# A change to a kernel

A Trainium2 kernel in Tile. Each change is traced through the code before it is run; then its result is given, and at the end why.

## The inputs

From the reference program:

~~~python
D_MODEL = 1024
BATCH = 1
SEQ = 1024
DEPTH = 1
HEAD_DIM = 64
ATTN_WIDTH = D_MODEL // 2
N_ATTN_HEADS = ATTN_WIDTH // HEAD_DIM
N_KV_HEADS = 2
GQA_GROUP = N_ATTN_HEADS // N_KV_HEADS
KV_WIDTH = N_KV_HEADS * HEAD_DIM
N_BRANCH = 3
MLP_WIDTH = D_MODEL - ATTN_WIDTH
MLP_GROUP_DIM = 64
N_MLP_GROUPS = MLP_WIDTH // MLP_GROUP_DIM
MIX_WIDTH = ATTN_WIDTH + MLP_WIDTH
IN_SIZES = (ATTN_WIDTH, KV_WIDTH, KV_WIDTH, KV_WIDTH, KV_WIDTH, KV_WIDTH, KV_WIDTH,
            N_BRANCH * N_ATTN_HEADS, MLP_WIDTH, MLP_WIDTH)
IN_WIDTH = sum(IN_SIZES)
CMP_LEN = 32
CMP_STRIDE = 16
CMP_HIDDEN = 256
SLC_LEN = 64
SLC_TOPK = 16
WINDOW = 512
QBLK = 64
CHUNK = 128
D_FF = -(-8 * D_MODEL // (3 * 256)) * 256
ALPHA = (2.0 * DEPTH) ** 0.25
BETA = (8.0 * DEPTH) ** -0.25
LN_EPS = 1e-5
NEG = -1e30
FORCED_SCORE = 1e6
kernel_name = "hymba_nsa_gmlp_deepnorm_adaln"
_first_inputs = setup_inputs
_narrow_inputs = setup_inputs
~~~

The reference program's inputs, by name, type and shape:

~~~text
x: float32 [1, 1024, 1024]
c: float32 [1, 1024]
w_ada: float32 [1, 1024, 6144]
b_ada: float32 [1, 6144]
w_in: float32 [1, 1024, 2328]
cmp_pos: float32 [1, 2, 32, 64]
cmp_w1: float32 [1, 2, 2048, 256]
cmp_w2: float32 [1, 2, 256, 64]
vn_g: float32 [1, 512]
vn_b: float32 [1, 512]
w_s: float32 [1, 8, 128, 128]
b_s: float32 [1, 8, 128]
out_g: float32 [1, 1024]
w_o: float32 [1, 1024, 1024]
ln1_g: float32 [1, 1024]
ln1_b: float32 [1, 1024]
w1: float32 [1, 1024, 2816]
w3: float32 [1, 1024, 2816]
w2: float32 [1, 2816, 1024]
ln2_g: float32 [1, 1024]
ln2_b: float32 [1, 1024]
~~~

## The kernel

This version passes the check below. Parts that the changes do not touch are left out, as marked.

~~~python
from contextlib import ExitStack
import concourse.bass as bass
import concourse.tile as tile
from concourse import mybir
from concourse.masks import make_identity
from concourse._compat import with_exitstack
F32 = mybir.dt.float32
F32R = mybir.dt.float32r
AF = mybir.ActivationFunctionType
ALU = mybir.AluOpType
AX = mybir.AxisListType.X
PSUM = bass.MemoryType.PSUM
S = 1024
D = 1024
NT = 8
NK = 8
NH = 8
# ... lines 18 to 22 left out
SLOPE = [2.0 ** -(h + 1) for h in range(NH)]
OFF = {"q": 0, "kc": 512, "vc": 640, "ksl": 768, "vsl": 896, "kwn": 1024, "vwn": 1152, "gt": 1280, "u": 1304, "v": 1816}
def f(ap):
    return ap.bitcast(F32)
@with_exitstack
def hymba_kernel(ctx, tc, x, c, w_ada, b_ada, w_in, cmp_pos, cmp_w1, cmp_w2, vn_g, vn_b, w_s, b_s,
# ... lines 29 to 31 left out
    w_ada, w_in, w_o, w1, w3, w2 = w_ada[0], w_in[0], w_o[0], w1[0], w3[0], w2[0]
    dma = nc.sync.dma_start
    def dump(name, ap):
        if dbg is not None and name in dbg:
            dma(dbg[name], ap)
    cst = ctx.enter_context(tc.tile_pool(name="cst", bufs=1))
    blk = ctx.enter_context(tc.tile_pool(name="blk", bufs=1))
    sml = ctx.enter_context(tc.tile_pool(name="sml", bufs=2))
    pss = ctx.enter_context(tc.tile_pool(name="pss", bufs=2, space=PSUM))
    psg = ctx.enter_context(tc.tile_pool(name="psg", bufs=4, space=PSUM))
    NB = 39
    NR = 5
    marks = []
    def mark(ins):
        marks.append(ins.ins)
    def load(o, i, la=4):
        d = dma(o, i)
        if len(marks) >= la:
            tc.add_manual_dep(d.ins, marks[-la].name,
                              mybir.DependencyInfo(mybir.DependencyClass.NoSync, mybir.DependencyReason.DATA), reason="pace")
        return d
    def RAW(nm="raw"):
        cnt[0] += 1
        return blk.tile([128, 1024], F32, tag="raw", name=f"{nm}{cnt[0]}", bufs=NR)
    cnt = [0]
    def B(shape=(128, 1024), dt=F32, nm="b"):
        cnt[0] += 1
        return blk.tile(list(shape), dt, tag="b", name=f"{nm}{cnt[0]}", bufs=NB)
    def H2(dt=F32, tag="h2", bufs=4):
        tag, bufs = ("pt", 4) if tag[:2] == "pt" else ("h2", 4)
        cnt[0] += 1
        return sml.tile([128, 512], dt, tag=tag, name=f"{tag}{cnt[0]}", bufs=bufs)
    def G(nm="g"):
        cnt[0] += 1
        return psg.tile([128, 512], F32, tag="g", name=f"{nm}{cnt[0]}", bufs=3)
    def mm3(o, lh, rh, start, stop, mk=True):
        nc.tensor.matmul(o, lh[0], rh[0], start=start, stop=False)
        nc.tensor.matmul(o, lh[0], rh[1], start=False, stop=False)
        r = nc.tensor.matmul(o, lh[1], rh[0], start=False, stop=stop)
        if stop and mk:
            mark(r)
    def rnd(e, o, i):
        if e == "A":
            nc.scalar.activation(o, i, AF.Copy)
        elif e == "P":
            nc.gpsimd.tensor_scalar(o, i, 1.0, 0.0, ALU.mult, ALU.add)
        else:
            nc.vector.tensor_copy(o, i)
    def sub(e, o, i, h):
        (nc.gpsimd if e == "P" else nc.vector).tensor_tensor(o, i, f(h), ALU.subtract)
    ident = cst.tile([128, 128], F32, name="ident")
    make_identity(nc, ident)
    ones = cst.tile([128, 128], F32, name="ones")
    nc.vector.memset(ones, 1.0)
    mhalf = cst.tile([128, 1], F32, name="mhalf")
    nc.vector.memset(mhalf, -0.5)
    def rstd(o, v, n, scale):
        nc.vector.tensor_scalar(o, v, scale, EPS, ALU.mult, ALU.add)
        nc.gpsimd.tensor_tensor(o, o, mhalf.to_broadcast([128, n]), ALU.pow)
    rows = cst.tile([88, 128], F32, name="rows")
    dma(rows[0:8], c.rearrange("o (k p) -> (o k) p", p=128))
    dma(rows[8:56], b_ada.rearrange("o (k p) -> (o k) p", p=128))
    dma(rows[56:64], ln1_g.rearrange("o (k p) -> (o k) p", p=128))
# ... lines 95 to 112 stand in the diff
    nc.vector.tensor_copy(cols, pc[:, 0:88])
    bcol, l1g, l1b, og, bs = cols[:, 8:56], cols[:, 56:64], cols[:, 64:72], cols[:, 72:80], cols[:, 80:88]
    cact = cst.tile([128, 8], F32, name="cact")
# ... lines 116 to 171 stand in the diff
            raw = RAW()
            for (s0, s1, d0) in j0:
                load(raw[:, :per * n].rearrange("p (k n) -> p k n", n=n)[:, :m, d0:d0 + s1 - s0],
                    src[k0 * 128:(k0 + m) * 128, s0:s1].rearrange("(k p) n -> p k n", p=128))
            h, l = B(dt=F32R, nm="wH"), B(dt=F32R, nm="wL")
            rnd(eh, h[:, :m * n], raw[:, :m * n])
            sub(el, l[:, :m * n], raw[:, :m * n], h[:, :m * n])
            for i in range(m):
                res.append((h[:, i * n:(i + 1) * n], l[:, i * n:(i + 1) * n]))
        return res
    def proj_ts(t, w, n, o):
        sl = slice(t * 128, (t + 1) * 128)
        for k in range(NK):
            mm3(o, (hH[k][:, sl], hL[k][:, sl]), w[k], k == 0, k == NK - 1)
    def proj_ws(w, hf, o):
        cs = slice(hf * 512, hf * 512 + 512)
# ... lines 188 to 193 left out
    dma(vnb, vn_b[0:1].to_broadcast([128, 512]))
    def g64(ap):
        return ap.rearrange("p (g d) -> p g d", d=64)
    def bc64(ap, n):
        return ap.unsqueeze(2).to_broadcast([128, n, 64])
    ws_raw = B(nm="ws")
# ... lines 200 to 224 stand in the diff
        nc.vector.tensor_scalar(st[:, 0:8], st[:, 0:8], 1.0 / 64, None, ALU.mult)
        nc.gpsimd.tensor_tensor(g64(gv), g64(gv), bc64(st[:, 0:8], 8), ALU.subtract)
        sq = H2(tag="sq", bufs=2)
        nc.scalar.activation(sq, gv, AF.Square)
        nc.vector.tensor_reduce(out=st[:, 8:16], in_=g64(sq), op=ALU.add, axis=AX)
        rstd(st[:, 8:16], st[:, 8:16], 8, 1.0 / 64)
# ... lines 231 to 239 stand in the diff
        if t % 2 == 0:
            yb = B(nm="ym")
            ym += [yb[:, 0:512], yb[:, 512:1024]]
            ym_blocks = yb
# ... lines 244 to 263 stand in the diff
        nc.scalar.activation(sq[:, :n * 64], y, AF.Square)
        nc.vector.tensor_reduce(out=st[:, 0:n], in_=g64(sq[:, :n * 64]), op=ALU.add, axis=AX)
        rstd(st[:, 0:n], st[:, 0:n], n, 1.0 / 64)
        e.tensor_tensor(g64(y), g64(y), bc64(st[:, 0:n], n), ALU.mult)
    for t in range(NT):
        st = sml.tile([128, 16], F32, name="st")
# ... lines 270 to 310 stand in the diff
    nc.vector.tensor_copy(posd[:, 0], posr)
    nc.vector.tensor_copy(posd[:, 1], posr)
    p = G("pp")
    nc.tensor.transpose(out=p[:, 0:64], in_=posd.rearrange("p a d -> p (a d)"), identity=ident[0:64, 0:64])
    posT = cst.tile([128, 64], F32, name="posT")
    nc.vector.tensor_copy(posT, p[:, 0:64])
    kcH = cst.tile([128, 2, 64], F32R, name="kcH")
    kcL = cst.tile([128, 2, 64], F32R, name="kcL")
    vcm = [cst.tile([128, 128], F32R, name=f"vcm{i}") for i in range(2)]
    for a in range(2):
        wk = split_w_ws(w_in, OFF["kc" if a == 0 else "vc"])
        kT = B(nm="kT")
        for hf in range(2):
# ... lines 324 to 329 stand in the diff
            nc.vector.memset(bv[:, :, :, 63:64], 0.0)
            for lp in range(2):
                for kv in range(2):
                    src = kT[kv * 64:kv * 64 + 64, :]
                    base = src[:, q * 16 + lp:q * 16 + lp + 1]
                    iv = bass.AP(tensor=base.tensor, offset=base.offset, ap=[list(base.ap[0]), [2, 8], [16, 63]])
                    pv = posT[kv * 64:kv * 64 + 64, a * 32 + q * 16 + lp:a * 32 + q * 16 + lp + 15:2]
# ... lines 337 to 339 left out
        for q in range(2):
# ... lines 341 to 343 left out
            for l4 in range(0, 8, 4):
                raw = RAW()
                r0 = (q * 8 + l4) * 128
                load(raw.rearrange("p (l n) -> p l n", l=4), cmp_w1[0, a, r0:r0 + 512].rearrange("(l p) n -> p l n", p=128))
                cH, cL = B(dt=F32R, nm="cH"), B(dt=F32R, nm="cL")
                rnd("P", cH, raw)
                sub("V", cL, raw, cH)
                for l in range(4):
                    s1 = slice((l4 + l) * 128, (l4 + l + 1) * 128)
# ... lines 353 to 370 stand in the diff
                nc.tensor.matmul(p[:, 0:128], w2d[:, i].rearrange("p a d -> p (a d)"), hT[:, i, :], start=(i == 0), stop=(i == 1))
            kf = kcH.rearrange("p v n -> p (v n)")
            rnd("A", kf, p[:, 0:128])
            sub("V", kcL.rearrange("p v n -> p (v n)"), p[:, 0:128], kf)
        else:
            for i in range(2):
                nc.tensor.matmul(p[:, 0:64], hT[:, i, :], w2a[:, i, :], start=(i == 0), stop=(i == 1))
            for kv in range(2):
                src = p[kv * 64:kv * 64 + 64, 0:64]
                for z in range(2):
                    d = vcm[kv][z * 64:z * 64 + 64]
                    rnd("A", d[:, 0:64], src)
                v0 = vcm[kv][kv * 64:kv * 64 + 64]
                for z in range(2):
                    sub("V", vcm[kv][z * 64:z * 64 + 64, 64:128], src, v0[:, 0:64])
# ... lines 386 to 407 stand in the diff
    gate = cst.tile([128, 8, 24], F32, name="gate")
    for t in range(NT):
        if t % 2 == 0:
            vb = B(dt=F32R, nm="V")
            V += [vb[:, 0:512], vb[:, 512:1024]]
        o = G("pvg")
        proj_ts(t, wvg, 280, o[:, 0:280])
        vv = V[t].rearrange("p (b z d) -> p b z d", b=4, z=2)
        ov = o[:, 0:256].rearrange("p (b d) -> p b d", d=64)
# ... lines 417 to 428 stand in the diff
        for a in range(2):
# ... lines 430 to 439 stand in the diff
            proj_ws(wq, hf, o)
            for a in range(2):
                h = pr + 4 * a
# ... lines 443 to 452 stand in the diff
    distw = dwc[:, 0:640]
    nc.gpsimd.affine_select(out=distm, in_=distm, pattern=[[-1, 1024]], compare_op=ALU.is_ge, fill=-BIG, base=896,
                            channel_multiplier=1)
    nc.gpsimd.affine_select(out=distw, in_=distm[:, 384:1024], pattern=[[1, 640]], compare_op=ALU.is_ge, fill=-BIG,
                            base=511 - 512, channel_multiplier=-1)
    distc = dwc[:, 640:760]
    nc.gpsimd.iota(distc, pattern=[[16, 120]], base=31 - 896, channel_multiplier=-1, allow_small_or_imprecise_dtypes=True)
    nc.gpsimd.affine_select(out=distc, in_=distc, pattern=[[-16, 120]], compare_op=ALU.is_ge, fill=-BIG, base=896 - 31,
                            channel_multiplier=1)
# ... lines 462 to 559 stand in the diff
    load(lag, ln1_g[0:1].to_broadcast([128, 1024]))
    nc.gpsimd.tensor_scalar(lag, lag, ALPHA, 0.0, ALU.mult, ALU.add)
    lab = B(nm="lab")
    load(lab, ln1_b[0:1].to_broadcast([128, 1024]))
    nc.gpsimd.tensor_scalar(lab, lab, ALPHA, 0.0, ALU.mult, ALU.add)
    def ln(r, z):
        st6 = sml.tile([128, 2, 6], F32, name="st6")
        mv = sml.tile([128, 4], F32, name="mv")
        for a in range(2):
            nc.vector.bn_stats(st6[:, a, :], r[:, a * 512:a * 512 + 512])
        nc.vector.bn_aggr(mv[:, 0:2], st6)
# ... lines 571 to 579 stand in the diff
            for j in range(4):
                nc.tensor.transpose(out=p[:, j * 128:(j + 1) * 128], in_=(ym[t] if a else Y[t])[:, j * 128:(j + 1) * 128],
                                    identity=ident)
            sl = slice(a * 512, a * 512 + 512)
            rnd("A", yH[:, sl], p)
# ... lines 585 to 587 left out
        for hf in range(2):
            o = G("pwo")
            cs = slice(hf * 512, hf * 512 + 512)
            for k in range(NK):
                ks = slice(k * 128, k * 128 + 128)
                mm3(o, (yH[:, ks], yL[:, ks]), (wo[k][0][:, cs], wo[k][1][:, cs]), k == 0, k == NK - 1)
# ... lines 594 to 606 stand in the diff
                    b1, b2 = B(dt=F32R, nm="h2H"), B(dt=F32R, nm="h2L")
                cs = slice((k % 2) * 512, (k % 2) * 512 + 512)
                h2H[hf, k], h2L[hf, k] = b1[:, cs], b2[:, cs]
                p = G("pz")
                for j in range(4):
                    nc.tensor.transpose(out=p[:, j * 128:(j + 1) * 128], in_=Z[hf * 4 + j][:, k * 128:(k + 1) * 128],
                                        identity=ident)
# ... lines 614 to 636 left out
    for g in range(NG):
        r1, r3 = load_up(w1, g), load_up(w3, g)
        acts = []
        for ff in range(2):
            s1 = split_up(r1, ff, "P")
# ... lines 642 to 648 stand in the diff
                    p = G("pf")
                    for k in range(NK):
                        ws = slice(k * 128, k * 128 + 128)
                        mm3(p, (w[0][:, ws], w[1][:, ws]), (h2H[hf, k], h2L[hf, k]), k == 0, k == NK - 1)
                    o.append(p)
                s = H2(tag="hf")
                nc.scalar.activation(s, o[0], AF.Silu)
                nc.vector.tensor_tensor(s, s, o[1], ALU.mult)
                rnd("P", aH[:, cs], s)
                sub("V", aL[:, cs], s, aH[:, cs])
        w2s = []
        for ff in range(2):
# ... lines 661 to 667 stand in the diff
            w2s.append((h, l))
        if g == NG - 1:
            l2g = B(nm="l2g")
            load(l2g, ln2_g[0:1].to_broadcast([128, 1024]))
            l2b = B(nm="l2b")
# ... lines 673 to 690 left out
def kernel(**inputs):
# ... lines 692 to 696 left out
    for name in _INS:
        a = _np.ascontiguousarray(inputs[name])
        arrays[f"in_{name}"] = a
        args.append(nc.dram_tensor(f"in_{name}", a.shape, mybir.dt.from_np(a.dtype), kind="ExternalInput").ap())
# ... lines 701 to 705 left out
~~~

## The check

Each version is built for the chip and then run in the instruction-level simulator with its race detector on. The run must end, and the outputs must be finite and agree with the reference within bounds. A version can fail by a data race, a semaphore race, a deadlock, NaN or inf, wrong values, a read of memory that it has not written, or a refusal by the build. The simulator fills memory that was never written with NaN and refuses most reads of bytes that still belong to an earlier tile. Tile gives a tile its slot at its first write; tiles of one tag take their slots in the order in which the code first writes them, while other ready work may be reordered; a deadlock over slots is found when the kernel is built. The race detector takes semaphore waits and drains, with what follows from them, as order. Queue order serves between TensorE's matmuls and transposes, except in the row-tile case below; on another engine it does not order a compute instruction's write after an earlier compute instruction's read, whatever the distance. It also counts as data races, when nothing orders them, two engines on one PSUM bank and 32-partition quadrant, reads included; two matmuls from different row tiles of one tiling mode into one bank and quadrant; and two Pool instructions in which different Q7 cores both read or both write the same 16 partitions, the cores being counted from each operand's start partition. A wait on an engine's compute instruction covers its earlier compute instructions. Most reads of SBUF or PSUM bytes last written under another tensor's name are refused, padding included.

## Change 1, to the kernel above

~~~diff
--- before.py
+++ after.py
@@ -95,18 +95,11 @@
     dma(rows[64:72], ln1_b.rearrange("o (k p) -> (o k) p", p=128))
     dma(rows[72:80], out_g.rearrange("o (k p) -> (o k) p", p=128))
     dma(rows[80:88], b_s[0])
-    wada = []
-    def load_ada(j0, hf, k):
-        t = RAW("ada")
-        load(t.rearrange("p (a n) -> p a n", a=2),
-            w_ada[k * 128:(k + 1) * 128, j0 * 1024:(j0 + 2) * 1024].rearrange("p (a n) -> p a n", a=2)[:, :, hf * 512:(hf + 1) * 512])
-        return t
     xt = []
-    for t in range(4):
+    def load_x(t):
         xb = B(nm="x")
         dma(xb, x[t * 128:(t + 1) * 128])
         xt.append(xb)
-    ada0 = [load_ada(0, 0, k) for k in range(NK)]
     pc = G("pc")
     nc.tensor.transpose(out=pc[:, 0:88], in_=rows, identity=ident[0:88, 0:88])
     cols = cst.tile([128, 88], F32, name="cols")
@@ -116,56 +109,84 @@
     nc.scalar.activation(cact, cols[:, 0:8], AF.Tanh, scale=0.5)
     nc.vector.scalar_tensor_tensor(cact, cact, 1.0, cols[:, 0:8], ALU.add, ALU.mult)
     nc.vector.tensor_scalar(cact, cact, 0.5, None, ALU.mult)
-    def ada_acc(tiles, acc):
-        for k in range(NK):
-            if k == 0:
-                nc.vector.tensor_scalar(acc, tiles[k], cact[:, 0:1], None, ALU.mult)
-            else:
-                nc.vector.scalar_tensor_tensor(acc, tiles[k], cact[:, k:k + 1], acc, ALU.mult, ALU.add)
     mod = cst.tile([128, 4, 8], F32, name="mod")
-    def ada_cols(acc, hf, m, j0):
-        p = G("pm")
+    def ada_fma(acc, w, k):
+        if k == 0:
+            nc.vector.tensor_scalar(acc, w, cact[:, 0:1], None, ALU.mult)
+        else:
+            nc.vector.scalar_tensor_tensor(acc, w, cact[:, k:k + 1], acc, ALU.mult, ALU.add)
+    def ada_cols(acc, m, j0, c0, n):
         for a in range(2):
-            for kk in range(4):
-                o = a * 4 + kk
-                nc.tensor.matmul(p[:, o:o + 1], acc[:, a * 512 + kk * 128:a * 512 + (kk + 1) * 128], ones[:, 0:1],
-                                 start=True, stop=True)
-        for a in range(2):
+            p = G("pm")
+            for i in range(n):
+                nc.tensor.transpose(out=p[:, i * 128:(i + 1) * 128], in_=acc[:, a, i * 128:(i + 1) * 128], identity=ident)
+            o = mod[:, m + a, c0:c0 + n]
+            nc.vector.tensor_reduce(out=o, in_=p[:, 0:n * 128].rearrange("p (i q) -> p i q", q=128), op=ALU.add, axis=AX)
             j = j0 + a
-            nc.vector.scalar_tensor_tensor(mod[:, m + a, hf * 4:hf * 4 + 4], p[:, a * 4:a * 4 + 4], float(a),
-                                           bcol[:, j * 8 + hf * 4:j * 8 + hf * 4 + 4], ALU.add, ALU.add)
-    acc0 = B(nm="acc")
-    ada_acc(ada0, acc0)
-    ada_cols(acc0, 0, 0, 0)
-    ada1 = [load_ada(0, 1, k) for k in range(NK)]
-    acc1 = B(nm="acc")
-    ada_acc(ada1, acc1)
-    ada_cols(acc1, 1, 0, 0)
-    for t in range(4, 8):
-        xb = B(nm="x")
-        dma(xb, x[t * 128:(t + 1) * 128])
-        xt.append(xb)
+            nc.vector.scalar_tensor_tensor(o, o, float(a), bcol[:, j * 8 + c0:j * 8 + c0 + n], ALU.add, ALU.add)
+    wvH, wvL = [], []
+    def load_wv(k2):
+        raw = RAW()
+        dma(raw.rearrange("p (k n) -> p k n", k=2),
+            w_in[k2 * 256:(k2 + 1) * 256, OFF["v"]:OFF["v"] + 512].rearrange("(k p) n -> p k n", p=128))
+        h, l = B(dt=F32R, nm="wH"), B(dt=F32R, nm="wL")
+        rnd("A", h, raw)
+        sub("V", l, raw, h)
+        for i in range(2):
+            wvH.append(h[:, i * 512:(i + 1) * 512])
+            wvL.append(l[:, i * 512:(i + 1) * 512])
+    adat = {}
+    def load_ada_q(q):
+        for k2 in range(4):
+            t = B(nm="ada")
+            for kk in range(2):
+                r0 = (k2 * 2 + kk) * 128
+                dma(t[:, kk * 512:(kk + 1) * 512].rearrange("p (a n) -> p a n", a=2),
+                    w_ada[r0:r0 + 128, 0:2048].rearrange("p (a n) -> p a n", a=2)[:, :, q * 256:(q + 1) * 256])
+            adat[q, k2] = t
     hH = [B(dt=F32R, nm="hH") for _ in range(NK)]
     hL = [B(dt=F32R, nm="hL") for _ in range(NK)]
-    for hf in range(2):
+    def make_h(k, hf):
         cs = slice(hf * 512, hf * 512 + 512)
+        p = G("pt")
+        for j in range(4):
+            nc.tensor.transpose(out=p[:, j * 128:(j + 1) * 128], in_=xt[hf * 4 + j][:, k * 128:(k + 1) * 128],
+                                identity=ident)
+        t = H2(tag="hf")
+        nc.scalar.activation(t, p, AF.Identity, scale=mod[:, 1, k:k + 1], bias=mod[:, 0, k:k + 1])
+        rnd("P", hH[k][:, cs], t)
+        sub("V", hL[k][:, cs], t, hH[k][:, cs])
+    load_ada_q(0)
+    for t in range(4):
+        load_x(t)
+    load_wv(0)
+    for q in range(1, 4):
+        load_ada_q(q)
+        load_wv(q)
+    for t in range(4, 8):
+        load_x(t)
+    acc4 = [pss.tile([128, 2, 512], F32, tag="s", name=f"pv0_{i}") for i in range(2)]
+    for q in range(4):
+        aq = H2(tag="aq")
         for k in range(NK):
-            p = G("pt")
-            for j in range(4):
-                nc.tensor.transpose(out=p[:, j * 128:(j + 1) * 128], in_=xt[hf * 4 + j][:, k * 128:(k + 1) * 128],
-                                    identity=ident)
-            t = H2(tag="hf")
-            nc.scalar.activation(t, p, AF.Identity, scale=mod[:, 1, k:k + 1], bias=mod[:, 0, k:k + 1])
-            rnd("P", hH[k][:, cs], t)
-            sub("V", hL[k][:, cs], t, hH[k][:, cs])
-    def split_w_ws(src, j0, eh="P", el="V"):
+            ada_fma(aq, adat[q, k // 2][:, (k % 2) * 512:(k % 2) * 512 + 512], k)
+        ada_cols(aq.rearrange("p (a n) -> p a n", a=2), 0, 0, q * 2, 2)
+        for k in (2 * q, 2 * q + 1):
+            make_h(k, 0)
+            for t in range(4):
+                sl = slice(t * 128, (t + 1) * 128)
+                mm3(acc4[t // 2][:, t % 2, :], (hH[k][:, sl], hL[k][:, sl]), (wvH[k], wvL[k]), k == 0, k == NK - 1)
+    for k in range(NK):
+        make_h(k, 1)
+    wv = list(zip(wvH, wvL))
+    def split_w_ws(src, j0, eh="A", el="V"):
         raw = RAW()
         load(raw.rearrange("p (k n) -> p k n", k=NK), src[:, j0:j0 + 128].rearrange("(k p) n -> p k n", p=128))
         h, l = B(dt=F32R, nm="wH"), B(dt=F32R, nm="wL")
         rnd(eh, h, raw)
         sub(el, l, raw, h)
         return h, l
-    def split_w_ts(src, j0, n, per, eh="P", el="V"):
+    def split_w_ts(src, j0, n, per, eh="A", el="V"):
         res = []
         for k0 in range(0, NK, per):
             m = min(per, NK - k0)
@@ -200,25 +221,70 @@
     dma(ws_raw.rearrange("p (g s) -> p g s", g=8), w_s[0].rearrange("g t s -> t g s"))
     nc.gpsimd.affine_select(out=ws_raw.rearrange("p (g s) -> p g s", g=8), in_=ws_raw.rearrange("p (g s) -> p g s", g=8),
                             pattern=[[0, 8], [-1, 128]], compare_op=ALU.is_ge, fill=0.0, base=0, channel_multiplier=1)
-    wsH, wsL = B(dt=F32R, nm="wsH"), B(dt=F32R, nm="wsL")
+    bg = []
+    def bgstep(n=1):
+        for _ in range(n):
+            if bg:
+                bg.pop(0)()
+    def ada_tiles(view, acc):
+        def one(k):
+            t = RAW("ada")
+            load(t.rearrange("p (a n) -> p a n", a=2), view[k * 128:(k + 1) * 128].rearrange("p (a n) -> p a n", a=2)
+                 if len(view.shape) == 2 else view[k * 128:(k + 1) * 128], 3)
+            ada_fma(acc(), t, k)
+        for k in range(NK):
+            bg.append(lambda k=k: one(k))
+    def lazy(nm):
+        c_ = []
+        def get():
+            if not c_:
+                c_.append(B(nm=nm))
+            return c_[0]
+        return get
+    rowt = {}
+    def ada_row(j, nm):
+        acc = lazy("acc")
+        ada_tiles(w_ada[:, j * 1024:(j + 1) * 1024], acc)
+        def fin():
+            br = RAW("br")
+            load(br[0:1], b_ada[0:1, j * 1024:(j + 1) * 1024])
+            nc.vector.tensor_tensor(acc()[0:1], acc()[0:1], br[0:1], ALU.add)
+            o = rowt[nm] = B(nm=nm)
+            for hf in range(2):
+                p = G("pr")
+                nc.tensor.matmul(p, ones, acc()[:, hf * 512:hf * 512 + 512], start=True, stop=True)
+                nc.vector.tensor_scalar(o[:, hf * 512:hf * 512 + 512], p, 1.0, None, ALU.add)
+        bg.append(fin)
+    ada_row(2, "g1r")
+    for hf in range(2):
+        acc_ = lazy("acc")
+        ada_tiles(w_ada[:, 3072:5120].rearrange("p (a n) -> p a n", a=2)[:, :, hf * 512:(hf + 1) * 512], acc_)
+        bg.append(lambda hf=hf, acc_=acc_: ada_cols(acc_().rearrange("p (a n) -> p a n", a=2), 2, 3, hf * 4, 4))
+    A2 = cst.tile([128, 8], F32, name="A2")
+    B2 = cst.tile([128, 8], F32, name="B2")
+    def fin_ab():
+        nc.vector.tensor_tensor(A2, l1g, mod[:, 3, :], ALU.mult)
+        nc.vector.tensor_tensor(B2, l1b, mod[:, 3, :], ALU.mult)
+        nc.vector.tensor_tensor(B2, B2, mod[:, 2, :], ALU.add)
+    bg.append(fin_ab)
+    ada_row(5, "g2r")
+    wsT = B(nm="wsT")
     for a in range(2):
         p = G("pws")
         for g in range(4):
             nc.tensor.transpose(out=p[:, g * 128:(g + 1) * 128], in_=ws_raw[:, (a * 4 + g) * 128:(a * 4 + g + 1) * 128],
                                 identity=ident)
-        sl = slice(a * 512, a * 512 + 512)
-        rnd("A", wsH[:, sl], p)
-        sub("V", wsL[:, sl], p, wsH[:, sl])
-    wv = split_w_ts(w_in, [(OFF["v"], OFF["v"] + 512, 0)], 512, 2)
-    vnH = [[None] * 2 for _ in range(2)]
-    vnL = [[None] * 2 for _ in range(2)]
+        rnd("A", wsT[:, a * 512:a * 512 + 512], p)
+    vn = [None] * 4
     for t in range(NT):
-        a, b = t // 4, t % 4
-        if b % 2 == 0:
-            vnH[a][b // 2], vnL[a][b // 2] = B(dt=F32R, nm="vnH"), B(dt=F32R, nm="vnL")
-        o = G("pv")
-        proj_ts(t, wv, 512, o)
-        gv = H2(tag="gv", bufs=2)
+        if t % 2 == 0:
+            vn[t // 2] = B(nm="vn")
+        gv = vn[t // 2][:, (t % 2) * 512:(t % 2) * 512 + 512]
+        if t < 4:
+            o = acc4[t // 2][:, t % 2, :]
+        else:
+            o = G("pv")
+            proj_ts(t, wv, 512, o)
         nc.scalar.activation(gv, o, AF.Gelu_apprx_tanh)
         st = sml.tile([128, 16], F32, name="st")
         nc.vector.tensor_reduce(out=st[:, 0:8], in_=g64(gv), op=ALU.add, axis=AX)
@@ -231,9 +297,7 @@
         nc.vector.tensor_tensor(g64(gv), g64(gv), bc64(st[:, 8:16], 8), ALU.mult)
         nc.gpsimd.tensor_tensor(gv, gv, vng, ALU.mult)
         nc.gpsimd.tensor_tensor(gv, gv, vnb, ALU.add)
-        sl = slice((b % 2) * 512, (b % 2) * 512 + 512)
-        rnd("A", vnH[a][b // 2][:, sl], gv)
-        sub("V", vnL[a][b // 2][:, sl], gv, vnH[a][b // 2][:, sl])
+        bgstep()
     wu = split_w_ts(w_in, [(OFF["u"], OFF["u"] + 512, 0)], 512, 2)
     ym = []
     for t in range(NT):
@@ -244,20 +308,18 @@
         o = G("pu")
         proj_ts(t, wu, 512, o)
         nc.scalar.activation(ym[t], o, AF.Gelu_apprx_tanh)
+        bgstep()
         if t % 2 == 0:
             continue
-        a, b2 = t // 4, (t % 4) // 2
-        vh, vl = vnH[a][b2], vnL[a][b2]
+        vv = vn[t // 2].rearrange("p (n g d) -> p n g d", n=2, d=64)
         for g in range(0, 8, 4):
-            o = pss.tile([128, 1024], F32, tag="s", name=f"psv{t}_{g}")
+            o = G("psv")
             for gg in range(4):
-                oo = o[:, gg * 256:gg * 256 + 128]
-                ws = slice((g + gg) * 128, (g + gg + 1) * 128)
-                pick = lambda v: v.rearrange("p (n g d) -> p n g d", n=2, d=64)[:, :, g + gg, :]
-                mm3(oo, (wsH[:, ws], wsL[:, ws]), (pick(vh), pick(vl)), True, True, False)
+                nc.tensor.matmul(o[:, gg * 128:(gg + 1) * 128], wsT[:, (g + gg) * 128:(g + gg + 1) * 128], vv[:, :, g + gg, :],
+                                 start=True, stop=True)
             for gg in range(4):
                 yv = ym_blocks.rearrange("p (n g d) -> p n g d", n=2, d=64)[:, :, g + gg, :]
-                nc.vector.scalar_tensor_tensor(yv, o[:, gg * 256:gg * 256 + 128].rearrange("p (n d) -> p n d", d=64),
+                nc.vector.scalar_tensor_tensor(yv, o[:, gg * 128:(gg + 1) * 128].rearrange("p (n d) -> p n d", d=64),
                                                bs[:, g + gg:g + gg + 1], yv, ALU.add, ALU.mult)
     def rms(y, n, st, e):
         sq = H2(tag="sq", bufs=2)
@@ -270,41 +332,6 @@
         rms(ym[t], 8, st, nc.gpsimd)
     for t in range(NT):
         dump(f"ym{t}", ym[t])
-    def ada_sec(j0):
-        accs = []
-        for hf in range(2):
-            acc = B(nm="acc")
-            ada_acc([load_ada(j0, hf, k) for k in range(NK)], acc)
-            accs.append(acc)
-        return accs
-    def load_ada1(j, k):
-        t = RAW("ada")
-        load(t, w_ada[k * 128:(k + 1) * 128, j * 1024:(j + 1) * 1024])
-        return t
-    def ada_row(j, o):
-        acc = B(nm="acc")
-        ada_acc([load_ada1(j, k) for k in range(NK)], acc)
-        br = RAW("br")
-        load(br[0:1], b_ada[0:1, j * 1024:(j + 1) * 1024])
-        nc.vector.tensor_tensor(acc[0:1], acc[0:1], br[0:1], ALU.add)
-        for hf in range(2):
-            p = G("pr")
-            nc.tensor.matmul(p, ones, acc[:, hf * 512:hf * 512 + 512], start=True, stop=True)
-            nc.vector.tensor_scalar(o[:, hf * 512:hf * 512 + 512], p, 1.0, None, ALU.add)
-    g1r = B(nm="g1r")
-    ada_row(2, g1r)
-    a34 = ada_sec(3)
-    for hf in range(2):
-        ada_cols(a34[hf], hf, 2, 3)
-    g2r = B(nm="g2r")
-    ada_row(5, g2r)
-    dump("mod", mod.rearrange("p a b -> p (a b)"))
-    dump("g1r", g1r)
-    A2 = cst.tile([128, 8], F32, name="A2")
-    B2 = cst.tile([128, 8], F32, name="B2")
-    nc.vector.tensor_tensor(A2, l1g, mod[:, 3, :], ALU.mult)
-    nc.vector.tensor_tensor(B2, l1b, mod[:, 3, :], ALU.mult)
-    nc.vector.tensor_tensor(B2, B2, mod[:, 2, :], ALU.add)
     posr = cst.tile([64, 64], F32, name="posr")
     dma(posr, cmp_pos[0].rearrange("a l d -> (a l) d"))
     posd = cst.tile([64, 2, 64], F32, name="posd")
@@ -324,6 +351,7 @@
             o = G("pk")
             proj_ws(wk, hf, o)
             rnd("A", kT[:, hf * 512:hf * 512 + 512], o)
+            bgstep()
         bb = [B(nm="blk") for _ in range(2)]
         for q in range(2):
             bv = bb[q].rearrange("p (l v n) -> p l v n", l=8, v=2)
@@ -353,18 +381,19 @@
                     s2 = slice(l * 256, (l + 1) * 256)
                     mm3(hid[:, 0:256], (bH[:, s1], bL[:, s1]), (cH[:, s2], cL[:, s2]),
                         q == 0 and l4 + l == 0, q == 1 and l4 + l == 7)
-        hs = sml.tile([128, 256], F32, name="hs", bufs=1)
+        cb = B(nm="cb")
+        hs = cb[:, 0:256]
         nc.scalar.activation(hs, hid[:, 0:256], AF.Gelu_apprx_tanh)
         p = G("ph")
         for i in range(2):
             nc.tensor.transpose(out=p[:, i * 128:(i + 1) * 128], in_=hs[:, i * 128:(i + 1) * 128], identity=ident)
-        hT = sml.tile([128, 2, 128], F32, name="hT", bufs=1)
-        nc.vector.tensor_copy(hT.rearrange("p a n -> p (a n)"), p[:, 0:256])
-        w2a = sml.tile([128, 2, 64], F32, name="w2a")
+        hT = cb[:, 256:512].rearrange("p (a n) -> p a n", a=2)
+        nc.vector.tensor_copy(cb[:, 256:512], p[:, 0:256])
+        w2a = cb[:, 512:640].rearrange("p (a d) -> p a d", a=2)
         dma(w2a, cmp_w2[0, a].rearrange("(i p) d -> p i d", p=128))
         p = G("pk2")
         if a == 0:
-            w2d = sml.tile([128, 2, 2, 64], F32, name="w2d")
+            w2d = cb[:, 640:896].rearrange("p (a z d) -> p a z d", a=2, z=2)
             for i in range(2):
                 nc.vector.tensor_copy(w2d[:, :, i, :], w2a)
             for i in range(2):
@@ -386,22 +415,23 @@
     dump("kcH", f(kcH.rearrange("p v n -> p (v n)")))
     dump("vc0", f(vcm[0]))
     dump("vc1", f(vcm[1]))
-    KH, KL = {}, {}
+    KHb = {(br, hf): B(dt=F32R, nm="KH") for br in range(2) for hf in range(2)}
+    KLb = {hf: B(dt=F32R, nm="KL") for hf in range(2)}
+    KH = lambda br, kv, hf: KHb[br, hf][:, kv * 512:(kv + 1) * 512]
+    KL = lambda br, hf: KLb[hf][:, br * 512:(br + 1) * 512]
     for br, nm in ((0, "ksl"), (1, "kwn")):
         wk = split_w_ws(w_in, OFF[nm])
-        KL[br] = B(dt=F32R, nm="KL")
-        for kv in range(2):
-            KH[br, kv] = B(dt=F32R, nm="KH")
         for hf in range(2):
-            cs = slice(hf * 512, hf * 512 + 512)
             o = G("pk")
             proj_ws(wk, hf, o)
             for kv in range(2):
                 ps = slice(kv * 64, kv * 64 + 64)
                 po = slice(64 - kv * 64, 128 - kv * 64)
-                rnd("A", KH[br, kv][ps, cs], o[ps])
-                sub("V", KL[br][ps, cs], o[ps], KH[br, kv][ps, cs])
-                rnd("A" if kv else "V", KH[br, kv][po, cs], o[ps])
+                kh = KH(br, kv, hf)
+                rnd("A", kh[ps], o[ps])
+                sub("V", KL(br, hf)[ps], o[ps], kh[ps])
+                rnd("A" if kv else "V", kh[po], o[ps])
+            bgstep()
     vg = [(OFF["vsl"], OFF["vsl"] + 128, 0), (OFF["vwn"], OFF["vwn"] + 152, 128)]
     wvg = split_w_ts(w_in, vg, 280, 3)
     V = []
@@ -417,12 +447,14 @@
         rnd("A", vv[:, :, 0, :], ov)
         sub("V", vv[:, :, 1, :], ov, vv[:, :, 0, :])
         nc.scalar.activation(gate[:, t, :], o[:, 256:280], AF.Tanh, scale=0.5)
+        bgstep()
     gv2 = gate.rearrange("p t g -> p (t g)")
     nc.vector.tensor_scalar(gv2, gv2, 0.5, 0.5, ALU.mult, ALU.add)
     g0 = gate[:, 0, :].rearrange("p (h b) -> p h b", b=3)[:, :, 0]
     nc.gpsimd.affine_select(out=g0, in_=g0, pattern=[[0, 8]], compare_op=ALU.is_ge, fill=0.0, base=-31, channel_multiplier=1)
     dump("gate", gv2)
-    Q = [None] * NH
+    Qb = {(kv, hf, p): B(dt=F32R, nm="Q") for kv in range(2) for hf in range(2) for p in range(2)}
+    Q = lambda h, hf: Qb[h // 4, hf, h % 4 // 2][:, (h % 2) * 512:(h % 2) * 512 + 512]
     for pr in range(4):
         raw = RAW()
         rv = raw.rearrange("p (k a n) -> p k a n", k=NK, a=2)
@@ -430,10 +462,8 @@
             j0 = (pr + 4 * a) * 64
             load(rv[:, :, a, :], w_in[:, j0:j0 + 64].rearrange("(k p) n -> p k n", p=128))
         wq = (B(dt=F32R, nm="wH"), B(dt=F32R, nm="wL"))
-        rnd("P", wq[0], raw)
+        rnd("A", wq[0], raw)
         sub("V", wq[1], raw, wq[0])
-        for a in range(2):
-            Q[pr + 4 * a] = B(dt=F32R, nm="Q")
         for hf in range(2):
             cs = slice(hf * 512, hf * 512 + 512)
             o = G("pq")
@@ -443,10 +473,10 @@
                 sc = 0.125 / SLOPE[h]
                 ps = slice(a * 64, a * 64 + 64)
                 po = slice(64 - a * 64, 128 - a * 64)
-                nc.scalar.activation(Q[h][ps, cs], o[ps], AF.Copy, scale=sc)
-                nc.vector.scalar_tensor_tensor(Q[h][po, cs], o[ps], sc, f(Q[h][ps, cs]), ALU.mult, ALU.subtract)
-    dump("Q0", f(Q[0]))
-    dump("Q5", f(Q[5]))
+                qt = Q(h, hf)
+                nc.scalar.activation(qt[ps], o[ps], AF.Copy, scale=sc)
+                nc.vector.scalar_tensor_tensor(qt[po], o[ps], sc, f(qt[ps]), ALU.mult, ALU.subtract)
+            bgstep()
     distm = B(nm="distm")
     dwc = B(nm="dwc")
     nc.gpsimd.iota(distm, pattern=[[1, 1024]], base=-896, channel_multiplier=-1, allow_small_or_imprecise_dtypes=True)
@@ -462,98 +492,168 @@
     dump("distm", distm)
     dump("distw", distw)
     dump("distc", distc)
+    bgstep(100)
     def softmax(P, ps, master, slope, nm, den):
         nc.vector.tensor_tensor_reduce(out=P, in0=ps, in1=master, scale=-slope, scalar=3.0e38, op0=ALU.add, op1=ALU.min,
                                        accum_out=nm)
         nc.scalar.activation(P, P, AF.Exp, scale=-1.0, bias=nm, accum_out=den)
-    Y = []
-    for i in range(NT):
-        if i % 2 == 0:
-            yb = B(nm="y")
-            Y += [yb[:, 0:512], yb[:, 512:1024]]
-        qs = slice(i * 128, (i + 1) * 128)
-        for kv in range(2):
-            hs4 = range(kv * 4, kv * 4 + 4)
-            ot = psg.tile([128, 512], F32, tag="ot", name=f"ot{i}_{kv}", bufs=1)
-            gv3 = gate[:, i, :].rearrange("p (h b) -> p h b", b=3)[:, kv * 4:kv * 4 + 4, :]
-            kq = slice(kv * 64, kv * 64 + 64)
-            for br in (0, 2, 1):
-                st = sml.tile([128, 3, 4], F32, name="ast", bufs=4)
-                if br == 0:
-                    W, J0, J1 = 64, 0, 0
-                elif br == 1:
-                    W, J0, J1 = (i + 1) * 128, 0, i + 1
+    def rms(y, n, st, e):
+        sq = H2(tag="sq", bufs=2)
+        nc.scalar.activation(sq[:, :n * 64], y, AF.Square)
+        nc.vector.tensor_reduce(out=st[:, 0:n], in_=g64(sq[:, :n * 64]), op=ALU.add, axis=AX)
+        rstd(st[:, 0:n], st[:, 0:n], n, 1.0 / 64)
+        e.tensor_tensor(g64(y), g64(y), bc64(st[:, 0:n], n), ALU.mult)
+    ORDER = list(range(NT - 1, -1, -1))
+    units = [(i, kv, br) for i in ORDER for kv in range(2) for br in (0, 2, 1)]
+    Y = [None] * NT
+    ots, stt, PP = {}, {}, {}
+    def span(u):
+        i, kv, br = u
+        if br == 0:
+            return 0, 64
+        return (0 if br == 1 else max(0, i - 4) * 128), (i + 1) * 128
+    def gcol(i, h, br):
+        return gate[:, i, h * 3 + br:h * 3 + br + 1]
+    def stage_a(u, hh):
+        i, kv, br = u
+        hf = i // 4
+        qs = slice((i % 4) * 128, (i % 4) * 128 + 128)
+        lo, hi = span(u)
+        if br == 0:
+            ps = pss.tile([128, 1024], F32, tag="s", name=f"pc{i}_{kv}")
+            Pc = sml.tile([128, 4, 64], F32, name="Pc", bufs=3)
+            st = sml.tile([128, 3, 4], F32, name="ast", bufs=6)
+            for hh in range(4):
+                h = kv * 4 + hh
+                o = ps[:, hh * 256:hh * 256 + 256]
+                bcv = lambda a: a[:, kv:kv + 1, :].to_broadcast([128, 4, 64])
+                nc.tensor.matmul(o, Q(h, hf)[:, qs], bcv(kcH), start=True, stop=False)
+                nc.tensor.matmul(o, Q(h, hf)[:, qs], bcv(kcL), start=False, stop=True)
+            for hh in range(4):
+                h = kv * 4 + hh
+                softmax(Pc[:, hh, :], ps[:, hh * 256:hh * 256 + 64], distc[:, 56 - 8 * i:120 - 8 * i], SLOPE[h],
+                        st[:, 0, hh:hh + 1], st[:, 1, hh:hh + 1])
+            nc.vector.reciprocal(st[:, 2, :], st[:, 1, :])
+            for hh in range(4):
+                nc.gpsimd.tensor_scalar(Pc[:, hh, :], Pc[:, hh, :], st[:, 2, hh:hh + 1], gcol(i, kv * 4 + hh, 0), ALU.mult, ALU.mult)
+            PP[u, 0] = Pc
+            return
+        h = kv * 4 + hh
+        kq = slice(kv * 64, kv * 64 + 64)
+        W = hi - lo
+        if hh == 0:
+            stt[u] = sml.tile([128, 3, 4], F32, name="ast", bufs=6)
+        st = stt[u]
+        ps = pss.tile([128, 1024], F32, tag="s", name=f"ps{i}_{h}_{br}")
+        for kf in range(2):
+            a, b = max(lo, kf * 512), min(hi, kf * 512 + 512)
+            if a >= b:
+                continue
+            if b - a < 256:
+                if a == kf * 512:
+                    b = a + 256
                 else:
-                    W, J0, J1 = min(i + 1, 5) * 128, max(0, i - 4), i + 1
-                Ps = []
-                if br == 0:
-                    Pc = sml.tile([128, 4, 64], F32, name="Pc", bufs=2)
-                    ps = pss.tile([128, 1024], F32, tag="s", name=f"pc{i}_{kv}")
-                for hh, h in enumerate(hs4):
-                    if br == 0:
-                        o = ps[:, hh * 256:hh * 256 + 256]
-                        bcv = lambda a: a[:, kv:kv + 1, :].to_broadcast([128, 4, 64])
-                        nc.tensor.matmul(o, Q[h][:, qs], bcv(kcH), start=True, stop=False)
-                        nc.tensor.matmul(o, Q[h][:, qs], bcv(kcL), start=False, stop=True)
-                        P = Pc[:, hh, :]
-                        softmax(P, o[:, 0:64], distc[:, 56 - 8 * i:120 - 8 * i], SLOPE[h], st[:, 0, hh:hh + 1], st[:, 1, hh:hh + 1])
-                    else:
-                        ps = pss.tile([128, 1024], F32, tag="s", name=f"ps{i}_{h}_{br}")
-                        p0 = 128 if W == 640 else 0
-                        for n0, n1 in ((p0, min(512, max(W, 256))), (512, p0 + W)):
-                            if n1 <= n0:
-                                continue
-                            ks = slice(J0 * 128 + n0 - p0, J0 * 128 + n1 - p0)
-                            nc.tensor.matmul(ps[:, n0:n1], Q[h][:, qs], KH[br - 1, kv][:, ks], start=True, stop=False)
-                            nc.tensor.matmul(ps[:, n0:n1], Q[h][kq, qs], KL[br - 1][kq, ks], start=False, stop=True)
-                        P = B(nm="P")[:, 0:W]
-                        m = distm[:, 1024 - W:1024] if br == 1 else distw[:, 640 - W:640]
-                        softmax(P, ps[:, p0:p0 + W], m, SLOPE[h], st[:, 0, hh:hh + 1], st[:, 1, hh:hh + 1])
-                    Ps.append(P)
-                nc.vector.reciprocal(st[:, 2, :], st[:, 1, :])
-                nc.vector.tensor_tensor(st[:, 2, :], st[:, 2, :], gv3[:, :, br], ALU.mult)
-                if br == 0:
-                    nc.gpsimd.tensor_tensor(Pc, Pc, st[:, 2, :].unsqueeze(2).to_broadcast([128, 4, 64]), ALU.mult)
-                    pt = G("ptc")
-                    for hh in range(4):
-                        nc.tensor.transpose(out=pt[0:64, hh * 128:(hh + 1) * 128], in_=Pc[:, hh, :], identity=ident)
-                    pc2 = H2(dt=F32R, tag="ptH", bufs=2)
-                    rnd("A", pc2[0:64], pt[0:64])
-                    sub("V", pc2[64:128], pt[0:64], pc2[0:64])
-                    nc.tensor.matmul(ot, vcm[kv], pc2, start=True, stop=False)
-                else:
-                    for hh in range(4):
-                        nc.gpsimd.tensor_scalar(Ps[hh], Ps[hh], st[:, 2, hh:hh + 1], 0.0, ALU.mult, ALU.add)
-                    for j in range(J0, J1):
-                        pt = G("ptp")
-                        for hh in range(4):
-                            nc.tensor.transpose(out=pt[:, hh * 128:(hh + 1) * 128], in_=Ps[hh][:, (j - J0) * 128:(j - J0 + 1) * 128],
-                                                identity=ident)
-                        ph, pl = H2(dt=F32R, tag="ptH", bufs=2), H2(dt=F32R, tag="ptL", bufs=2)
-                        rnd("A", ph, pt)
-                        sub("V", pl, pt, ph)
-                        vs = V[j][:, ((br - 1) * 2 + kv) * 128:((br - 1) * 2 + kv + 1) * 128]
-                        last = br == 1 and j == J1 - 1
-                        nc.tensor.matmul(ot, vs, ph, start=False, stop=False)
-                        lastpv = nc.tensor.matmul(ot, vs, pl, start=False, stop=last)
-            mark(lastpv)
+                    a = b - 256
+            ks = slice(a - kf * 512, b - kf * 512)
+            nc.tensor.matmul(ps[:, a:b], Q(h, hf)[:, qs], KH(br - 1, kv, kf)[:, ks], start=True, stop=False)
+            nc.tensor.matmul(ps[:, a:b], Q(h, hf)[kq, qs], KL(br - 1, kf)[kq, ks], start=False, stop=True)
+        P = B(nm="P")[:, 0:W]
+        m = distm[:, 1024 - W:1024] if br == 1 else distw[:, 640 - W:640]
+        softmax(P, ps[:, lo:hi], m, SLOPE[h], st[:, 0, hh:hh + 1], st[:, 1, hh:hh + 1])
+        nc.vector.reciprocal(st[:, 2, hh:hh + 1], st[:, 1, hh:hh + 1])
+        nc.gpsimd.tensor_scalar(P, P, st[:, 2, hh:hh + 1], gcol(i, h, br), ALU.mult, ALU.mult)
+        PP[u, hh] = P
+    def stage_t(u, j):
+        i, kv, br = u
+        lo, hi = span(u)
+        pt = G("pt")
+        if br == 0:
+            for hh in range(4):
+                nc.tensor.transpose(out=pt[0:64, hh * 128:(hh + 1) * 128], in_=PP[u, 0][:, hh, :], identity=ident)
+            pc2 = H2(dt=F32R, tag="ptH")
+            rnd("A", pc2[0:64], pt[0:64])
+            sub("V", pc2[64:128], pt[0:64], pc2[0:64])
+            return pc2, None
+        for hh in range(4):
+            nc.tensor.transpose(out=pt[:, hh * 128:(hh + 1) * 128], in_=PP[u, hh][:, j * 128 - lo:(j + 1) * 128 - lo],
+                                identity=ident)
+        ph, pl = H2(dt=F32R, tag="ptH"), H2(dt=F32R, tag="ptL")
+        rnd("A", ph, pt)
+        sub("V", pl, pt, ph)
+        return ph, pl
+    def stage_v(u, j, hl):
+        i, kv, br = u
+        if br == 0:
+            ots[i, kv] = psg.tile([128, 512], F32, tag="ot", name=f"ot{i}_{kv}", bufs=1)
+            nc.tensor.matmul(ots[i, kv], vcm[kv], hl[0], start=True, stop=False)
+            return
+        ot = ots[i, kv]
+        vs = V[j][:, ((br - 1) * 2 + kv) * 128:((br - 1) * 2 + kv + 1) * 128]
+        last = br == 1 and j == i
+        nc.tensor.matmul(ot, vs, hl[0], start=False, stop=False)
+        r = nc.tensor.matmul(ot, vs, hl[1], start=False, stop=last)
+        if last:
+            mark(r)
             os_ = H2(tag="os", bufs=2)
             nc.scalar.activation(os_, ot, AF.Copy)
-            po = G("po")
-            for hh in range(4):
-                nc.tensor.transpose(out=po[:, hh * 128:(hh + 1) * 128], in_=os_[:, hh * 128:(hh + 1) * 128], identity=ident)
-            nc.vector.tensor_reduce(out=Y[i][:, kv * 256:kv * 256 + 256].rearrange("p (h d) -> p h d", d=64),
-                                    in_=po.rearrange("p (h z d) -> p h d z", z=2, d=64), op=ALU.add, axis=AX)
-        dump(f"ya{i}", Y[i])
-        st = sml.tile([128, 16], F32, name="st")
-        rms(Y[i], 8, st, nc.gpsimd)
+            ots[i, kv] = os_
+    def stage_e(i, kv):
+        po = G("po")
+        for hh in range(4):
+            nc.tensor.transpose(out=po[:, hh * 128:(hh + 1) * 128], in_=ots[i, kv][:, hh * 128:(hh + 1) * 128], identity=ident)
+        if Y[i] is None:
+            yb = B(nm="y")
+            Y[i - i % 2], Y[i - i % 2 + 1] = yb[:, 0:512], yb[:, 512:1024]
+        nc.vector.tensor_reduce(out=Y[i][:, kv * 256:kv * 256 + 256].rearrange("p (h d) -> p h d", d=64),
+                                in_=po.rearrange("p (h z d) -> p h d z", z=2, d=64), op=ALU.add, axis=AX)
+        if kv == 1:
+            st = sml.tile([128, 16], F32, name="st")
+            rms(Y[i], 8, st, nc.gpsimd)
+    asteps, csteps = [], []
+    for u in units:
+        lo, hi = span(u)
+        n = 1 if u[2] == 0 else 4
+        w = 2.0 if u[2] == 0 else (hi - lo) / 128.0
+        asteps += [(u, hh, w) for hh in range(n)]
+        csteps += [(u, j) for j in ([0] if u[2] == 0 else range(lo // 128, hi // 128))]
+    PMAX, LEAD, TL = 10, 40.0, 1
+    na, adone, cdone, live = 0, 0.0, 0.0, 0
+    emitted = {}
+    tq, eq = [], []
+    with tc.manual_schedule():
+        for n in range(len(csteps) + TL):
+            if n < len(csteps):
+                u, j = csteps[n]
+                need = units.index(u)
+                while na < len(asteps):
+                    au, hh, w = asteps[na]
+                    must = units.index(au) <= need
+                    if not must and (live >= PMAX or adone - cdone >= LEAD):
+                        break
+                    stage_a(au, hh)
+                    adone += w
+                    live += au[2] != 0
+                    na += 1
+                tq.append((u, j, stage_t(u, j)))
+            if n >= TL:
+                u, j, hl = tq.pop(0)
+                stage_v(u, j, hl)
+                lo, hi = span(u)
+                cdone += 2.0 if u[2] == 0 else 4.0
+                if u[2] and (j + 1) * 128 == hi:
+                    live -= 4
+                    if u[2] == 1:
+                        eq.append((n + 2, u[0], u[1]))
+            while eq and (n >= eq[0][0] or n == len(csteps) + TL - 1):
+                _, i, kv = eq.pop(0)
+                stage_e(i, kv)
     wo = []
     for k in range(NK):
         raw = RAW("wor")
         load(raw, w_o[k * 128:(k + 1) * 128])
-        nc.vector.scalar_tensor_tensor(raw, raw, og[:, k:k + 1], g1r, ALU.mult, ALU.mult)
+        nc.vector.scalar_tensor_tensor(raw, raw, og[:, k:k + 1], rowt["g1r"], ALU.mult, ALU.mult)
         h, l = B(dt=F32R, nm="woH"), B(dt=F32R, nm="woL")
-        rnd("P", h, raw)
+        rnd("A", h, raw)
         sub("V", l, raw, h)
         wo.append((h, l))
     lag = B(nm="lag")
@@ -571,9 +671,9 @@
         rstd(mv[:, 2:3], mv[:, 1:2], 1, 1.0)
         nc.vector.scalar_tensor_tensor(mv[:, 3:4], mv[:, 0:1], -1.0, mv[:, 2:3], ALU.mult, ALU.mult)
         nc.scalar.activation(z, r, AF.Identity, scale=mv[:, 2:3], bias=mv[:, 3:4])
-    R, Z = [], []
+    R, Z = [None] * NT, [None] * NT
     h2H, h2L = {}, {}
-    for t in range(NT):
+    for n_, t in enumerate(ORDER):
         yH, yL = B(dt=F32R, nm="yH"), B(dt=F32R, nm="yL")
         for a in range(2):
             p = G("py")
@@ -594,13 +694,13 @@
             nc.vector.scalar_tensor_tensor(xr[:, cs], xr[:, cs], ALPHA, o, ALU.mult, ALU.add)
         z = B(nm="z")
         ln(xr, z)
-        Z.append(z)
+        Z[t] = z
         r = B(nm="R")
         nc.gpsimd.tensor_tensor(r, z, lag, ALU.mult)
         nc.gpsimd.tensor_tensor(r, r, lab, ALU.add)
-        R.append(r)
+        R[t] = r
         dump(f"R{t}", r)
-        if t % 4 == 3:
+        if n_ % 4 == 3:
             hf = t // 4
             for k in range(NK):
                 if k % 2 == 0:
@@ -642,7 +742,7 @@
             s3 = split_up(r3, ff, "P")
             aH, aL = B(dt=F32R, nm="aH"), B(dt=F32R, nm="aL")
             acts.append((aH, aL))
-            for hf in range(2):
+            for hf in (1, 0):
                 cs = slice(hf * 512, hf * 512 + 512)
                 o = []
                 for w in (s1, s3):
@@ -661,7 +761,7 @@
             raw = RAW("w2r")
             r0 = (g * 2 + ff) * 128
             load(raw, w2[r0:r0 + 128])
-            nc.vector.tensor_tensor(raw, raw, g2r, ALU.mult)
+            nc.vector.tensor_tensor(raw, raw, rowt["g2r"], ALU.mult)
             h, l = B(dt=F32R, nm="w2H"), B(dt=F32R, nm="w2L")
             rnd("P", h, raw)
             sub("V", l, raw, h)
~~~

### Trace

1. Hunks in order.
- Prologue: `wada` and `load_ada` go; `load_x(t)` replaces the direct loads.
- Modulation: `ada_cols` uses transposes plus a reduce. Section 0/1 comes in four quarters (16 `ada` tiles, tag "b"). `load_wv` fills `wvH/wvL`. `acc4` takes both "s" slots of `pss`.
- Background queue `bg`: `ada_tiles`, `ada_row`, `fin_ab`, one item per `bgstep()`, using tags "raw", "b" and "g".
- gMLP: `wsT` and `vn` stay F32; `psv` moves from "s" to "g".
- Compression scratch moves into `cb` (tag "b").
- `KHb/KLb/Qb` are keyed by sequence half.
- Attention is a manual pipeline `stage_a/t/v/e`, in descending order of `i`.
- The tail follows `ORDER`.

2. Is the new `ada_cols` right? `aq` is `[128,(a 2, n 256)]`. For q=0, transposing `acc[:, a, 0:128]` puts column n on partition n, and the reduce over q' sums the 128 rows. The output is `mod[:, a, 0:2]`; q=3 gives columns 6:8. The bias slice is `bcol[:, j*8+c0 : +n]`. In the later call n=4 fills 512 columns, one bank. `make_h(2q..2q+1, 0)` reads columns that are already written. This holds.

3. Does `acc4` mix accumulation groups? `acc4[t // 2][:, t % 2, :]` is 512 fp32, exactly one bank for each t. Four groups occupy four banks, each opened at k=0. The Trainium skill says a first matmul clears the bits of its own 2 KiB bank only, so no group clears another. Gelu reads them after k=7. `psv` has four `start=True, stop=True` groups in one bank, none of which accumulates, so clearing is harmless.

4. Do the opening tiles fit in NB=39? ada 16 + x 8 + wv 8 = 32. The first quarter's h tiles make 36, while its four ada tiles are freed by the FMAs. Later quarters each free four and add four. After `make_h(k,1)`: h 16 + wv 8, plus small items. It fits.

5. `bg` count: row 2 has 9 items, two halves 18, `fin_ab` 1, row 5 has 9, total 37. Steps: v 8, u 8, kT 4, K 4, V 8, Q 8 = 40. Item 37, which writes `g2r`, therefore falls at step 37: Q loop, pr=2, hf=0. `rowt["g1r"]` is written at step 9, long before `wo`. Both names exist before their reads.

6. `cb` ranges are 0:256, 256:512, 512:640 and 640:896, disjoint. All four are written before the matmuls that read them.

7. Tag "b" in the Q loop. Tiles live before it: hH+hL 16 (proj for pr=3 still reads them), ym 4, g1r 1, KHb 4, KLb 2, V 4, and the row-5 `acc`, later `g2r`, 1. That makes 32. `wq` adds 2.
- pr=0: `Qb[h // 4, hf, h % 4 // 2]` with h=0 and 4, hf=0 and 1, first-writes four tiles: 32+2+4 = 38.
- pr=1: h=1 and 5 have the same `h % 4 // 2` = 0, so it adds no tile.
- pr=2: `wq` again makes 38. hf=0 writes `Qb[0,0,1]` (39) and `Qb[1,0,1]` (40).

8. Can `Qb[1,0,1]` wait for `wq` to be freed? That needs the hf=1 projection to finish, which needs a "g" slot. In code order, "g" receives `pq` of hf=0 (still held, its second head unwritten), then item 37's two `pr` tiles. Those drain into `o = rowt[nm] = B(nm=nm)`, whose first write stands behind `Qb[1,0,1]`. The three "g" slots are full, and hf=1's `pq` has none. This is a cycle.

9. Does the count agree with the passing code? There the same sum at pr=3 is h 16 + ym 4 + g1r, g2r 2 + K 6 + V 4 + Q 6 + wq 2 = 40, one above 39, although that version passes. So the printed lines leave the sum at least one too high there; the cause is not visible. Lower every figure by one: step 8's `Qb[1,0,1]` fits at 39, both `pr` matmuls run, `acc` is freed and `g2r` gets its slot. Step 8 alone is therefore not certain.

10. Go on to pr=3 with the lowered figure. The older code gave pr=3 its own `Q[3]` and `Q[7]`, written after the projection, so their results could stay in "g" until `wq` and h were freed. Now all eight Q tiles are first written by pr=2, hf=1. Before pr=3: 16+4+2+6+4+8 = 40, lowered to 39. Then `wq = (B(dt=F32R, nm="wH"), B(dt=F32R, nm="wL"))` needs two more. Nothing frees before the pr=3 projection: h is read by it, Q, K and V by attention, ym and g1r by the tail. The demand is two above that of the passing code at the same point. Only a hidden slack of three tiles would avoid the stall.

11. Attention, briefly. i=7, br=2: lo=384, hi=1024; kf=0 widens to 256:512, kf=1 is 512:1024; softmax reads 384:1024, all written. i=0: 0:256, read 0:128. i=4, br=1: kf=1 widens to 512:768. In these br=1 and br=2 score tiles each bank has one group. Tag "b" here is K 6 + Q 8 + V 4 + ym 4 + dist 2 + rows 2 = 26, plus Y 2 and PMAX 10 = 38 in the first half. The hf=1 Q tiles are freed before the later Y tiles. "pt" holds ph and pl of two steps, four slots. "ot" is copied to `os_` before the next unit opens it. `Pc` has at most three live.

12. Gate: `gcol` reads column h*3+br, as the older view did. Two fp32 pointer scalars share a dtype, which the Trainium skill requires on VectorE; the Pool form keeps one dtype also. The tail mirrors the old counts: at the fourth tile wo 16, ym 2, Y 2, g2r, lag, lab, R 4, Z 4, h2 8 = 39, unchanged by the reversal.

13. Weighing: values, banks and reads hold in the places traced. The one place that does not close is slot tag "b" at the end of the Q loop, where `Qb` moves the last two first writes ahead of pr=3's `wq`, whose projection alone frees h. The unresolved single tile of step 9 leaves real doubt. Forecast: the build finds a slot deadlock in the Q loop.

Verdict before the run: it deadlocks (chance of passing: 45 in 100).

### Result

The version deadlocked.

~~~text
DeadlockException: Deadlock detected!
Tile Q300_1989 (needed by I-2205, InstActivation from kernel.py::477) is waiting for a slot of tag 'b' of pool 'blk' (bufs=39); all of that tag's slots are held by KH243_1540, KH244_1541, KH245_1542, KH246_1543, KL247_1544, KL248_1545, Q293_1982, Q294_1983, Q295_1984, Q296_1985, Q297_1986, Q298_1987, Q299_1988, V272_1716, V277_1779, V282_1853, V288_1917, g1r143_825, g2r320_2171, hH2_95, hH3_96, hH4_97, hH5_98, hH6_99, hH7_100, hH8_101, hH9_102, hL10_103, hL11_104, hL12_105, hL13_106, hL14_107, hL15_108, hL16_109, hL17_110, ym140_795, ym151_880, ym158_957, ym165_1034.
If the tiles on a line above must be live at the same time, raise bufs= for their tag or give some of them another tag.
  line 802, in kernel: with tile.TileContext(nc) as tc:
~~~

## Trying a fix

Step 10 found it: all eight Q tiles open before pr=3. Q300 is `Qb[1,1,1]`, first written at pr=2, hf=1. The 39 holders are h 16, ym 4, KH/KL 6, V 4, Q 7, g1r, g2r: Q300 makes 40, pr=3's `wq` 42, so three slots must be saved.

~~~diff
--- before.py
+++ after.py
@@ -268,5 +268,4 @@
         nc.vector.tensor_tensor(B2, B2, mod[:, 2, :], ALU.add)
     bg.append(fin_ab)
-    ada_row(5, "g2r")
     wsT = B(nm="wsT")
     for a in range(2):
@@ -454,6 +453,6 @@
     nc.gpsimd.affine_select(out=g0, in_=g0, pattern=[[0, 8]], compare_op=ALU.is_ge, fill=0.0, base=-31, channel_multiplier=1)
     dump("gate", gv2)
-    Qb = {(kv, hf, p): B(dt=F32R, nm="Q") for kv in range(2) for hf in range(2) for p in range(2)}
-    Q = lambda h, hf: Qb[h // 4, hf, h % 4 // 2][:, (h % 2) * 512:(h % 2) * 512 + 512]
+    Qb = {(p, hf): B(dt=F32R, nm="Q") for p in range(4) for hf in range(2)}
+    Q = lambda h, hf: Qb[h % 4, hf][:, (h // 4) * 512:(h // 4) * 512 + 512]
     for pr in range(4):
         raw = RAW()
@@ -493,4 +492,5 @@
     dump("distw", distw)
     dump("distc", distc)
+    ada_row(5, "g2r")
     bgstep(100)
     def softmax(P, ps, master, slope, nm, den):
~~~

Pairing heads pr and pr+4 opens two Q tiles per `pr`, six before pr=3. Row 5 now starts after the Q loop. The pr=3 sum is h 16, ym 4, g1r 1, K 6, V 4, Q 6, `wq` 2 = 39, exactly full; its Q tiles wait in two "g" slots until h is freed. Attention should peak at 38. A second fault in the manual pipeline or the tail, never reached before, is the main risk. Chance of passing: 70 in 100.

The patched version passed the check.

The patched version passed. This bears out that too many tiles were held before pr=3's projection: by the printed lines pairing saves two slots there, and moving row 5 saves one. The sentence "so three slots must be saved" is not proved by the pass: by the same count pairing alone gives 40, the sum at which the unchanged kernel passes, and it was not run without the move of row 5. The patch cures the fault and keeps the half-sequence tiles. It gives up row 5's spread over the V and Q loops: the 28 earlier items are used up in the V loop, and row 5's nine items all stand in `bgstep(100)`. The pass does not show the forecast's 39 and 38. The simulator settles nothing about the chip.

## Why change 1 failed

The deciding rule is Tile's: tiles of one tag take their slots in code order of first write. `wq` of pr=3 stands behind Q300, and only that `wq`'s projection can free hH and hL. K, V and Q wait for attention. Before the change, `Q[pr + 4 * a]` put the first writes of Q[3] and Q[7] after pr=3's first projection, with their results held in "g".

On a chip. The build stops while the instructions are being ordered, so no program exists and nothing reaches a chip.

The trace in hindsight. The forecast of the first run was right, and step 10 decided it: `Qb` brings first writes ahead of pr=3's `wq`. The tile at which it stalls is one request earlier, Q300 itself.

Step 8, "This is a cycle", is false: the two `pr` matmuls fit the three "g" slots beside `pq`, and they free `acc`, so `Qb[1,0,1]` gets its slot. The message lists all Q tiles before Q300, and g2r, as holders.

Step 9, "Lower every figure by one", is not borne out: 16+4+2+6+4+7 is exactly the 39 holders listed. It was a guess; why the passing code fits at 40 is not explained here.

Step 10, "lowered to 39", is false: eight Q tiles make 40, so Q300 stalls before `wq` asks.

The doubt weighed in step 13 is settled for the failing version.

To carry over. When tiles are regrouped so that one tile serves several loop trips, recount the tag's slots at each first write, and check whether the work that frees the oldest tiles itself needs slots of that tag later in code order.
